# A change to a kernel

A Trainium2 kernel in raw Bass. Each change is traced through the code before it is run; then its result is given, and at the end why.

## The inputs

From the reference program:

~~~python
D_MODEL = 1024
BATCH = 1
SEQ = 256
DEPTH = 1
ATTN_HEAD_DIM = 64
ATTN_HEADS = D_MODEL // ATTN_HEAD_DIM
ATTN_KV_HEADS = ATTN_HEADS // 4
ATTN_GROUP = ATTN_HEADS // ATTN_KV_HEADS
WINDOW = 128
MLSTM_HEADS = 8
MLSTM_V_DIM = D_MODEL // MLSTM_HEADS
MLSTM_QK_DIM = MLSTM_V_DIM // 2
MLSTM_CHUNK = 64
CONV_WIDTH = 4
GATE_SOFTCAP = 15.0
D_FF = ((8 * D_MODEL // 3 + 127) // 128) * 128
FFN_RESIDUAL_WEIGHT = 0.5
NORM_EPS = 1e-6
SZ_AQ = ATTN_HEADS * ATTN_HEAD_DIM
SZ_AK = ATTN_KV_HEADS * ATTN_HEAD_DIM
SZ_AV = ATTN_KV_HEADS * ATTN_HEAD_DIM
SZ_MQ = MLSTM_HEADS * MLSTM_QK_DIM
SZ_MK = MLSTM_HEADS * MLSTM_QK_DIM
SZ_MV = MLSTM_HEADS * MLSTM_V_DIM
SZ_MO = MLSTM_HEADS * MLSTM_V_DIM
SZ_MI = MLSTM_HEADS
SZ_MF = MLSTM_HEADS
SZ_GATES = 2 * D_MODEL
F_OFFSET = SPLIT_POINTS[7]
IN_WIDTH = SPLIT_POINTS[8] + SZ_GATES
MEM_TOKENS = 256
EPS = 1e-6
GLA_HEADS = 4
GLA_DK = 64
GLA_DV = 128
GLA_GATE_RANK = 16
GLA_GATE_NORM = 16.0
GLA_CHUNK = 64
MLA_HEADS = 8
MLA_V = 64
def setup_inputs(seed=0):
    out = dict(first_inputs(seed))
    for name, value in second_inputs(seed + 1).items():
        if name != "x":
            out[name + "_2"] = value
    return out
def setup_inputs(seed=0):
    import zlib
    import numpy as np
    out = dict(_drawn_inputs(seed))
    spreads = {}
    factors = {'attn_sinks': 7.427,
     'mlstm_head_norm': 2.941,
     'norm_mix_2': 3.087,
     'gla_gate_b_2': 2.87,
     'gla_out_norm_2': 7.546,
     'mla_q_a_norm_2': 8.0,
     'mla_kv_a_norm_2': 8.0,
     'mla_q_norm_2': 8.0,
     'mla_k_norm_2': 8.0,
     'norm_xa_2': 8.0,
     'norm_mem_2': 8.0,
     'xa_q_norm_2': 8.0,
     'xa_k_norm_2': 8.0,
     'norm_ffn_2': 13.47,
     'ffn_conv_b_2': 18.749}
    for name, (base, spread) in spreads.items():
        noise = np.random.default_rng([zlib.crc32(name.encode()), seed]).standard_normal(out[name].shape)
        drawn = base * np.exp(spread * noise) if base else spread * noise
        out[name] = __import__('jax').numpy.asarray(drawn.astype(out[name].dtype))
    for name, factor in factors.items():
        out[name] = (out[name] * factor).astype(out[name].dtype)
    return out
~~~

## The kernel

This version passes the check below. Parts that the changes do not touch are left out, as marked.

~~~python
import numpy as np
import concourse.bass as bass
from concourse import mybir
from contextlib import ExitStack
P = 128
T = 256
TB = T // P
D = 1024
DC = D // P
FF = 2816
FC = FF // P
FP = FC // 2
# ... lines 13 to 17 left out
C_ID, C_ONE = 0, 128
# ... lines 19 to 97 left out
def build(nc, A, consts, out):
# ... lines 99 to 103 left out
    with ctx:
        def sb(name, shape, dt=f32, scope=ctx):
            return scope.enter_context(nc.sbuf_tensor(name, shape, dt))
        sems = {}
        def S(name):
            name = SHARED.get(name, (name, 0))[0]
            if name not in sems:
                sems[name] = ctx.enter_context(nc.semaphore("s_" + name))
            return sems[name]
        def signal(name, count):
            return S(name), SHARED.get(name, (name, 0))[1] + count
# ... lines 115 to 121 left out
        sq = sb("sq", [P, 4, 512])
# ... lines 123 to 193 left out
        with ExitStack() as sc:
            sigo = sb("sigo", [P, 8, T], scope=sc)
            gate = sb("gate", [P, 16, T], scope=sc)
            with ExitStack() as s2:
                aq = sb("aq", [P, 8, T], scope=s2)
                with ExitStack() as s3:
                    prob1 = sb("prob1", [P, 2, 4, T], scope=s3)
                    mv = sb("mv", [P, TB, 8, P + 1], scope=s3)
                    probT1 = sb("probT1", [P, 2, 512], scope=s3)
                    akd = sb("akd", [P, 4, T], scope=s3)
                    av = sb("av", [P, TB, 256], scope=s3)
# ... lines 205 to 266 left out
        Q = [ctx.enter_context(nc.psum_tensor(f"part{i}", [P, 512], f32)) for i in range(6)]
        ident = cst[:, C_ID:C_ID + P]
        ones = cst[:, C_ONE:C_ONE + P]
        eps = cst[:, C_EPS:C_EPS + 1]
        def col(n, lo=0, hi=P):
            return vec[lo:hi, n:n + 1]
# ... lines 273 to 279 left out
            return ap.rearrange("p (c t) -> p c t", c=2)
        qk = pad[:, :, 3:T + 3]
        X_BANKS = (Q[1], Q[2], Q[3], Q[5])
# ... lines 283 to 288 stand in the diff
        xtok = ytok
        yl = xn[:, :, :].rearrange("p c t -> p (c t)").rearrange("p (g f) -> p g f", g=2)[:, :, 512:1024]\
            .rearrange("p g (c t) -> p g c t", c=2)
# ... lines 292 to 300 left out
        def across(ap, n):
            return ap.rearrange("p (h a) -> p h a", a=1).broadcast_to([P, ap.shape[1], n])
# ... lines 303 to 346 left out
        def split_hi(act, s, i=0, only=None):
# ... lines 348 to 353 left out
            if s in EXTRA:
                slab_used(act, s - 2)
                todo = parts(EXTRA[s], wh, slot)
                for n, (d, r) in enumerate(todo):
                    ins = nc.scalar.activation(d, r, ACT.Copy)
# ... lines 359 to 361 left out
            for half, (a, b) in enumerate(halves(nk)):
# ... lines 363 to 368 left out
                nc.scalar.activation(wh[:, slot, a * nw:b * nw], raw[:, slot, a * nw:b * nw],
                                     ACT.Copy).then_inc(S("w_hi"), 1)
# ... lines 371 to 389 left out
        def _(sp):
            sp.dma_start(cst[:, 0:P], consts[:, 0:P]).then_inc(S("ident"), 16)
# ... lines 392 to 423 left out
            def gains_and_biases():
# ... lines 425 to 429 left out
                for v, name in rows:
                    n = A[name].shape[1] // P
# ... lines 432 to 435 left out
                for v, lo, n in ((V_BQ, I_AQ, 10), (V_BMQK, I_MQK, 8), (V_BMO, I_MO, 8), (V_BG, I_G, 16)):
                    todo.append((vraw[v:v + n, 0, :], b[lo:lo + n * P].rearrange("(c p) -> c p", p=P)))
# ... lines 438 to 535 left out
        def _(pe):
# ... lines 537 to 576 left out
            def norm_sums(st):
                pe.wait_ge(*signal(st + "_hs", 1))
                for b in range(TB):
                    ins = mm(Q[0][:, T + b:T + b + 1], sq[:, 0, b * P:(b + 1) * P], ones[:, 0:1],
                             start=b == 0, stop=True, skip_group_check=True)
                if st != "n5":
                    ins.then_inc(S(st + "_ss"), 1)
            def gained_sums():
                pe.wait_ge(*signal("n5_hs2", 1))
                for b in range(TB):
                    ins = mm(Q[0][:, T + 2 + b:T + 3 + b], xn[:, 0, b * P:(b + 1) * P], ones[:, 0:1],
                             start=False, stop=True, skip_group_check=True)
                ins.then_inc(S("n5_ss"), 1)
            def norm_everywhere(st):
                pe.wait_ge(*signal(st + "_hs", 1))
                mm(Q[0][:, 0:T], ones, sq[:, 0, 0:T], start=True, stop=True).then_inc(S(st + "_ss"), 1)
            def norm_spread(st):
                pe.wait_ge(*signal(st + "_rc", 1))
                last = 4 if st == "n5" else 2
                for n in range(last):
                    ins = mm(Q[0][:, n * P:(n + 1) * P], rcol[:, n:n + 1].broadcast_to([P, P]), ident,
                             start=n == 0, stop=n == last - 1, skip_group_check=True)
                ins.then_inc(S(st + "_sp"), 1)
            def rows_of_x():
                acc_freed(pe, ACC0["xo"] + 2)
                acc_freed(pe, ACC0["xo"] + 3)
                for b in range(TB):
                    for g in range(2):
                        for c in range(4):
                            ins = nc.tensor.transpose(Q[1 + 2 * b + g][:, c * P:(c + 1) * P],
                                                      xT[:, 4 * g + c, b * P:(b + 1) * P], ident)
# ... lines 608 to 615 left out
            def product(s, i, nk, n, xh, xl, k0=0, first=True, last=True, tokens=False,
                        before=None, stacked=False, part=None, used=(1, 1), nw=256, c0=0, narrow=None, high=None, own=False, low_last=False, ahead=None):
                o, slot = L[n % 2], s % 2
                for half, (ka, kb) in enumerate(halves(nk)):
# ... lines 620 to 626 left out
                    for sweep, k in [(sweep, k) for sweep in sweeps for k in range(ka, kb)]:
# ... lines 628 to 636 left out
                        if own and k == 0:
                            mm(o[0:32, 0:T], wh[:, slot, c0:c0 + 32], xh[:, k0, :], start=True, stop=True, skip_group_check=True)
                        if narrow is not None and narrow[0] == k:
                            mm(narrow[1][0:32, 0:T], wh[:, slot, k * nw + c0:k * nw + c0 + 32], xh[:, k0 + k, :],
                               start=True, stop=True, skip_group_check=True)
                        for m in range(2):
# ... lines 643 to 654 left out
                            for q in sweep:
# ... lines 656 to 658 left out
                                ins = mm(dst, a, b, start=st and q == 0, stop=en_ and q == sweep[-1], skip_group_check=True)
# ... lines 660 to 688 left out
            def last_columns(s, n):
                banks = (L[n % 2], Q[5])
                for r in range(2):
                    slot = (s + r) % 2
                    for half, (ka, kb) in enumerate(halves(11)):
# ... lines 694 to 697 left out
                        for k, m in order:
                            c, t = slice(k * 256, (k + 1) * 256), slice(m * P, (m + 1) * P)
                            xa, xb = hh[:, 11 * r + k, t], hl[:, 11 * r + k, t]
                            for q, (a, b) in enumerate(((xa, wh[:, slot, c]), (xb, wh[:, slot, c]), (xa, wl[:, slot, c]))):
                                ins = mm(banks[m][:, 0:T], a, b, start=r + k + q == 0, stop=r == 1 and k == 10 and q == 2,
                                         skip_group_check=True)
# ... lines 704 to 706 left out
            def feed_forward(up, down, st, between=None, tokens=False):
# ... lines 708 to 719 left out
                for q in range(4):
# ... lines 721 to 724 left out
                    for r in range(2):
                        if q == 0:
                            pe.wait_ge(*signal(up + "_hl", FP if r else 6))
                        product(s + 2 * q + r, 0, 11, n + q, hh, hl, k0=11 * r, first=r == 0, last=r == 1, tokens=tokens,
# ... lines 729 to 766 stand in the diff
                    mm(Q[0][:, 0:P], stmp[:, 0, 0:P], stmp[:, 0, 0:P], start=True, stop=True, skip_group_check=True)
            pe.wait_ge(*signal("warm", 1))
            turning(3)
            pe.wait_ge(*signal("ident", 16))
            pe.wait_ge(*signal("g1_in", 16))
            nc.tensor.transpose(Q[4][:, 0:8], g1raw[0:8, :], cst[0:8, C_ID:C_ID + 8]).then_inc(S("g1_ps"), 1)
            def transpose_in(src, st, banks, pieces=range(4)):
                for j in pieces:
                    for c in range(2):
                        for b in range(TB):
                            o = (c * TB + b) * P
                            k = 2 * j + c
                            ins = nc.tensor.transpose(banks[j][:, o:o + P], src[:, b, k * P:(k + 1) * P], ident)
# ... lines 780 to 803 left out
            for half, (ka, kb) in enumerate(halves(8)):
                lo_ready(pe, VALUES, 0, half)
                for k in range(ka, kb):
                    c = slice(k * GW, (k + 1) * GW)
                    for m in range(2):
                        t = slice(m * P, (m + 1) * P)
                        mm(banks[m][:, 0:GW], ah[:, k, t], wh[:, slot, c], start=k == 0, stop=False, skip_group_check=True)
                        mm(banks[m][:, 0:GW], al[:, k, t], wh[:, slot, c], start=False, stop=False, skip_group_check=True)
                        ins = mm(banks[m][:, 0:GW], ah[:, k, t], wl[:, slot, c], start=False, stop=k == 7, skip_group_check=True)
                ins.then_inc(S("w_used"), 1)
            def gate_rows():
                acc_freed(pe, ACC0["wkv"] + 1)
                for n_ in range(2):
                    for b in range(TB):
                        o = n_ * T + b * P
                        ins = nc.tensor.transpose(Q[5][0:8, o:o + P], gtok[:, b, 8 * n_:8 * n_ + 8], ident)
                ins.then_inc(S("if_T"), 1)
            def a_scores(u, h):
                g, blk = u // 2, u % 2
                p0, hd = 64 * (h % 2), 4 * g + h
# ... lines 824 to 832 stand in the diff
                    for b in range(TB):
                        o = 256 + (n * TB + b) * 8
                        ins = nc.tensor.transpose(Q[5][:, o:o + 8], row[0:8, b * P:(b + 1) * P], cst[0:8, C_ID:C_ID + 8])
                ins.then_inc(S("m_col"), 1)
            def m_scores(h):
                p0 = 64 * (h % 2)
                bank = Q[h % 6]
                for b in range(TB):
                    ks = qk[p0:p0 + 64, 4 + h // 2, b * P:(b + 1) * P]
                    qs = qk[p0:p0 + 64, h // 2, b * P:T]
                    ins = mm(bank[:, b * 256:b * 256 + T - b * P], ks, qs, start=b == 0, stop=True, skip_group_check=True)
                ins.then_inc(S("m_qkT"), 1)
            def m_scores_first():
                pe.wait_ge(*signal("m_qk", 1))
                pe.wait_ge(*signal("at_mx", 32))
                pe.wait_ge(*signal("at_pt", 8))
                pe.wait_ge(*signal("at_yo", 8))
# ... lines 850 to 855 left out
            def m_numerators(g):
# ... lines 857 to 859 left out
                for n, h in enumerate(M_HEADS[g]):
                    first, second = numer(g, 0)[:, n, :], numer(g, 1)[:, n, :]
                    mm(first, w0[:, h, 0:P], mv[:, 0, h, :], start=n == 0, stop=True, skip_group_check=True)
                    mm(second, w0[:, h, P:T], mv[:, 0, h, :], start=n == 0, stop=False, skip_group_check=True)
                    ins = mm(second, w1[:, h, :], mv[:, 1, h, :], start=False, stop=True, skip_group_check=True)
                ins.then_inc(S("m_num"), 1)
            def mlstm_hooks(m):
                u, odd = divmod(m, 2)
                if odd and u < 8:
# ... lines 869 to 873 left out
                        19: lambda k: (k == 2 and m_numerators(1), k == 5 and m_numerators(2))}.get(m)
            s, n = SLAB0["wmqk"], ACC0["wmqk"]
# ... lines 876 to 889 stand in the diff
                open_acc(ACC0["pa"] + k)
                product(SLAB0["pa"] + k, 0, 8, ACC0["pa"] + k, eh, el, before=normed_input("at") if k == 0 else None, own=k == 0,
                        narrow=(1, Q[5]) if k == 2 else None)
            def m_transposes():
                pe.wait_ge(*signal("m_y", 3))
                for j in range(4):
                    for c in range(2):
                        for b in range(TB):
                            o, h = (c * TB + b) * P, 2 * j + c
                            ins = nc.tensor.transpose(Q[j][:, o:o + P], mtok[:, b, h * P:(h + 1) * P], ident)
# ... lines 900 to 912 left out
            def key_sums():
                pe.wait_ge(*signal("la_sq", 1))
                for b in range(TB):
                    mm(Q[1][:, b:b + 1], sq[:, 2, b * P:(b + 1) * P], ones[:, 0:1], start=b == 0, stop=True,
                       skip_group_check=True)
                pe.wait_ge(*signal("kpe", 1))
                for b in range(TB):
                    ins = mm(Q[1][:, 64 + 32 * b:96 + 32 * b], kr[:, b * P:(b + 1) * P], cst[:, C_FOLD:C_FOLD + 32],
                             start=False, stop=True, skip_group_check=True)
                ins.then_inc(S("kv_ps"), 1)
            def query_sums():
                pe.wait_ge(*signal("kv_rd", 1))
                acc_freed(pe, ACC0["w2"] + 1)
                for c in range(2):
                    for b in range(TB):
                        ins = mm(Q[1][:, 2 + b:3 + b], sq[:, 3, c * T + b * P:c * T + (b + 1) * P], ones[:, 0:1],
                                 start=c + b == 0, stop=c == 1, skip_group_check=True)
                ins.then_inc(S("qs_ps"), 1)
            def gate_logits():
                acc_freed(pe, ACC0["w2"])
                pe.wait_ge(*signal("n5_gs", 1))
                for c in range(2):
                    ins = mm(Q[0][:, c * T:(c + 1) * T], w2g[:, c * P:(c + 1) * P], kr[:, :],
                             start=c == 0, stop=True, skip_group_check=True)
# ... lines 937 to 986 left out
            def head_transposes(i):
# ... lines 988 to 990 left out
                for h in range(4):
                    c = (4 * g + h) * 96
                    ins = nc.tensor.transpose(HEAD_BANKS[i][0:96, h * P:(h + 1) * P], (qt if i % 2 else kt)[:, b, c:c + 96], ident)
                ins.then_inc(S("kq_T"), 1)
            def ml_scores(u):
                g, blk = u // 2, u % 2
                pe.wait_ge(*signal("kq_in", 8 if g else 3 + blk))
                if u >= 1:
                    pe.wait_ge(*signal("ml_pt", u))
                for h in range(4):
                    ins = mm(Q[h % 2][:, (h // 2) * 256:(h // 2) * 256 + (blk + 1) * P],
                             qh[0:96, 4 * g + h, blk * P:(blk + 1) * P], kh[0:96, 4 * g + h, 0:(blk + 1) * P],
                             start=True, stop=True, skip_group_check=True)
                ins.then_inc(S("ml_sc"), 1)
            def ml_transposes(u):
                pe.wait_ge(*signal("ml_pn", u + 1))
                for b in range(u % 2 + 1):
                    for h in range(4):
                        ins = nc.tensor.transpose(Q[b][:, h * P:(h + 1) * P], prob2[:, u % 2, h, b * P:(b + 1) * P], ident)
                ins.then_inc(S("ml_tp"), 1)
            def ml_outputs(u):
                g, blk = u // 2, u % 2
                pe.wait_ge(*signal("ml_pt", u + 1))
                pe.wait_ge(*(signal("ml_yo", u) if u >= 1 else signal("kq_in", 8)))
                for pair in range(2):
                    for b in range(blk + 1):
                        for odd in range(2):
                            h = 2 * pair + odd
                            c = (4 * g + h) * 64
                            ins = mm(Q[4][64 * odd:64 * odd + 64, pair * P:(pair + 1) * P], vm[:, b, c:c + 64],
                                     probT2[:, b, h * P:(h + 1) * P], start=pair + b == 0, stop=b == blk, skip_group_check=True)
                ins.then_inc(S("ml_pv"), 1)
            def gl_scores():
                acc_freed(pe, ACC0["gg"] + 1)
                pe.wait_ge(*signal("kq_in", 8))
                for b in range(TB):
                    for c in range(2):
                        ins = nc.tensor.transpose(Q[5][:, b * 256 + c * P:b * 256 + (c + 1) * P], ke[:, c, b * P:(b + 1) * P], ident)
                ins.then_inc(S("gl_keT"), 1)
                acc_freed(pe, ACC0["gg"] + 2)
                for c in range(2):
                    for b in range(TB):
                        for e in range(2):
                            p0 = 64 * e
                            t = slice(b * P, (b + 1) * P)
                            ins = mm(Q[2 + e][:, c * 256 + b * P:c * 256 + (b + 1) * P], ki[p0:p0 + 64, c, t], qd[p0:p0 + 64, c, t],
                                     start=c == 0 and b == 0, stop=True, skip_group_check=True)
                ins.then_inc(S("gl_att"), 1)
            def gl_increment(k):
# ... lines 1040 to 1046 left out
                bank = (Q[5], Q[2], Q[3])[k]
                for c in range(2):
                    ins = mm(bank[:, c * 256:(c + 1) * 256], ketok[p0:p0 + 64, k // 2, c * P:(c + 1) * P],
                             gv[p0:p0 + 64, k // 2, c * 256:(c + 1) * 256], start=c == 0, stop=True, skip_group_check=True)
                ins.then_inc(S("gl_dS"), 1)
            def gl_outputs():
                pe.wait_ge(*signal("gl_S", 3))
                for e in range(2):
                    bank, p0 = (Q[5], Q[2])[e], 64 * e
                    for b in range(TB):
                        for c in range(2):
                            o, h = b * 256 + c * P, 2 * c + e
                            mm(bank[:, o:o + P], att[:, e, c * 256 + b * P:c * 256 + (b + 1) * P], gv[:, b, h * P:(h + 1) * P],
                               start=b + c == 0, stop=False, skip_group_check=True)
                    for k in range(1, 4):
                        r0 = 64 * (k % 2)
                        for c in range(2):
                            o = k // 2 * 256 + c * P
                            ins = mm(bank[r0:r0 + 64, o:o + P], qd[p0:p0 + 64, c, k * 64:(k + 1) * 64],
# ... lines 1066 to 1080 left out
            def at(*steps):
# ... lines 1082 to 1136 left out
            def xq_sums(r):
# ... lines 1138 to 1140 left out
                for c in range(2):
                    for b in range(TB):
                        h = 2 * r + c
                        ins = mm(Q[1][:, b * 4 + h:b * 4 + h + 1], sq[:, 2 + r, c * T + b * P:c * T + (b + 1) * P], ones[:, 0:1],
                                 start=r + c + b == 0, stop=True, skip_group_check=True)
                ins.then_inc(S("xq_ss"), 1)
            def xa_scores(u):
# ... lines 1148 to 1151 left out
                for h in range(4):
                    o = Q[2 + 2 * u + h // 2][:, (h % 2) * 256:(h % 2 + 1) * 256]
                    mm(o, xqh[:, h, c], xkh[:, h, :], start=h % 2 == 0, stop=False, skip_group_check=True)
                    mm(o, xql[:, h, c], xkh[:, h, :], start=False, stop=False, skip_group_check=True)
                    ins = mm(o, xqh[:, h, c], xkl[:, h, :], start=False, stop=h % 2 == 1, skip_group_check=True)
                ins.then_inc(S("xa_sc"), 1)
            def xa_transposes(u):
                pe.wait_ge(*signal("xa_pn", u + 1))
                for b in range(TB):
                    for h in range(4):
                        ins = nc.tensor.transpose(Q[2 + 2 * u + b][:, h * P:(h + 1) * P], prob2[:, u, h, b * P:(b + 1) * P], ident)
                ins.then_inc(S("xa_tp"), 1)
            def xa_outputs(pair):
                def term(v, x, first=False, last=False):
                    for c in range(2):
                        h = 2 * pair + c
                        for b in range(TB):
                            ins = mm(Q[pair][:, c * T:(c + 1) * T], v[:, b, h * P:(h + 1) * P], x[:, b, h, :],
                                     start=first and c + b == 0, stop=last and c + b == 2, skip_group_check=True)
# ... lines 1171 to 1192 left out
            product(s, 0, 8, n, mo, mlo, tokens=True, before=at((3, lambda: xq_sums(0)), (3, lambda: xq_sums(1)), (3, lambda: xa_scores(0)), (5, lambda: xa_scores(1))))
            open_acc(n + 1)
            product(s + 1, 0, 8, n + 1, mo, mlo, tokens=True, before=at((3, lambda: xa_transposes(0)), (4, lambda: xa_transposes(1)), (6, lambda: xa_outputs(0))))
# ... lines 1196 to 1210 left out
        def _(act):
            A_ = nc.scalar.activation
            def norm_part(st, g, ready, j, src=xT, xh=ah):
                ready(act, j)
                for c in (2 * j, 2 * j + 1):
                    ins = A_(xh[:, c, :], src[:, c, :], ACT.Copy, scale=col(g + c))
                ins.then_inc(S(st + "_hi"), 1)
                ins = A_(sq[:, j, :], pairs(src, j), ACT.Square, scale=1.0 / 32)
# ... lines 1219 to 1258 left out
            def feed_forward(up, down, st, conv=False, part=None, between=None):
                s, n = SLAB0[up], ACC0[up]
                def body(i, last):
# ... lines 1262 to 1282 left out
                    A_(rpair(hh, i), hid[:, :], ACT.Copy).then_inc(S(up + "_hh"), 1)
# ... lines 1284 to 1293 left out
                        between(q)
                    split_hi(act, s + 2 * q + 2)
                if st == "n3":
# ... lines 1297 to 1303 stand in the diff
                        w = units[u] * P
                        A_(prob[:, u % 2, h, 0:w], prob[:, u % 2, h, 0:w], ACT.Exp, bias=rmx[:, u % 2, h:h + 1],
                           scale=-1.0, accum_out=rsm[:, u % 2, h:h + 1]).then_inc(S(st + "_ex"), 1)
                    if sinks:
                        act.wait_ge(*signal(st + "_sk", u + 1))
# ... lines 1309 to 1318 stand in the diff
            def first_load(ka, kb, sem):
                act.dma_start(raw[:, 0, ka * 256:kb * 256].rearrange("p (k c) -> p k c", k=kb - ka),
                              gate1[:, ka:kb, 0:256]).then_inc(S(sem), 16)
            def first_split(ka, kb, sem):
                A_(wh[:, 0, ka * 256:kb * 256], raw[:, 0, ka * 256:kb * 256], ACT.Copy).then_inc(S(sem), 1)
# ... lines 1324 to 1332 left out
            def first_hi(j):
                act.wait_ge(*signal("x_ps", j + 1))
                for c in range(2):
                    ins = A_(ah[:, 2 * j + c, :], X_BANKS[j][:, c * T:(c + 1) * T], ACT.Copy, scale=col(V_FFN1 + 2 * j + c))
# ... lines 1337 to 1348 left out
            A_(wh[:, 1, 0:1024], raw[:, 1, 0:1024], ACT.Copy).then_inc(S("w_hi"), 1)
# ... lines 1350 to 1361 left out
            def copies_and_sines(q):
                if q == 0:
                    for j in range(4):
                        A_(pairs(xT, j), X_BANKS[j][:, :], ACT.Copy).then_inc(S("x_ok"), 1)
# ... lines 1366 to 1392 left out
            def m_squares(g):
                act.wait_ge(*signal("m_num", g + 1))
                h0, n = M_HEADS[g][0], len(M_HEADS[g])
# ... lines 1396 to 1402 stand in the diff
                split_hi(act, s_mix + m + 1)
                if not odd and u < 8:
                    exps(u)
# ... lines 1406 to 1409 left out
                if odd and u < 8:
                    transposed(u)
                if m == 1:
# ... lines 1413 to 1415 left out
                    A_(ti[:, T:512], Q[5][0:8, T:512], ACT.Tanh, bias=bif[:, 3:4], scale=1.0 / 15).then_inc(S("if_use"), 1)
                    act.wait_ge(*signal("if_use", 1))
# ... lines 1418 to 1420 left out
                elif m == 8:
                    act.wait_ge(*signal("m_colr", 1))
# ... lines 1423 to 1428 left out
                elif m == 17:
                    act.wait_ge(*signal("at_yo", 8))
                    for j in range(4):
                        A_(pairs(eh, j), pairs(aq, j), ACT.Copy).then_inc(S("at_hi"), 1)
# ... lines 1433 to 1443 left out
            for j in range(4):
                act.wait_ge(*signal("mo_y", j + 1))
                A_(pairs(bh, j), pairs(xn, j), ACT.Copy).then_inc(S("mo_hi"), 1)
            split_hi(act, s + 4)
            s = SLAB0["pm"]
            for k in range(4):
                split_hi(act, s + k + 1)
                act.wait_ge(*signal("mg", k + 1))
                A_(pairs(ch, k), mgs[:, :], ACT.Copy).then_inc(S("mg_hi"), 1)
            updating("wo", lambda j: norm_part("n3", V_FFN2, from_accs("wo"), j))
            def memory_hi(q):
# ... lines 1455 to 1461 left out
                elif q < 3:
                    for j in (2 * q - 2, 2 * q - 1):
                        act.wait_ge(*signal("mem_ps", j + 1))
                        for c in range(2):
                            ins = A_(mo[:, 2 * j + c, :], Q[2 + j][:, c * T:(c + 1) * T], ACT.Copy, scale=col(V_MEM + 2 * j + c))
# ... lines 1467 to 1471 left out
            A_(cqh[:, 2, :], L[n % 2][:, 0:T], ACT.Copy, scale=col(V_KVA))
            act.wait_ge(*signal("n5_ps", 3))
            A_(sq[:, 2, 0:T], L[n % 2][:, 0:T], ACT.Square, scale=P ** -0.5).then_inc(S("la_sq"), 1)
# ... lines 1475 to 1487 left out
            for c in range(2):
                A_(cqh[:, c, :], L[n % 2][:, c * T:(c + 1) * T], ACT.Copy, scale=col(V_QA + c))
            A_(sq[:, 3, :], L[n % 2][:, :], ACT.Square, scale=1.0 / 16).then_inc(S("lq_sq"), 1)
            act.wait_ge(*signal("n5_sp", 1))
            act.wait_ge(*signal("n5_rs", 1))
            A_(std[:, 0:T], Q[0][:, T:512], ACT.Copy).then_inc(S("n5_gs"), 1)
            def key_squares(j):
# ... lines 1495 to 1498 left out
                A_(sq[:, j // 2, j % 2 * 256:j % 2 * 256 + 256].rearrange("p (h e) -> p h e", h=4), by_head(Q[2 + j][:, :], 4)[:, :, 0:64],
# ... lines 1500 to 1506 left out
            def values_in(j):
                b, g = j % 2, j // 2
                A_(by_head(vm[:, b, g * 256:(g + 1) * 256], 4), by_head(Q[2 + j][:, :], 4)[:, :, 64:P], ACT.Copy,
                   scale=akv[:, b:b + 1]).then_inc(S("vm"), 1)
            def heads_in(i):
                b, g = i // 2 % 2, i // 4
                act.wait_ge(*signal("kq_T", (1, 3, 2, 4)[i] if i < 4 else i + 1))
                bank = (Q[0], Q[1], Q[4], Q[5], Q[2], Q[3], Q[4], Q[5])[i]
                x = by_head(bank[0:96, :], 4)
                if i % 2:
                    ins = A_(qh[0:96, 4 * g:4 * g + 4, b * P:(b + 1) * P], x, ACT.Copy)
                else:
                    ins = A_(kh[0:96, 4 * g:4 * g + 4, b * P:(b + 1) * P], x, ACT.Copy, scale=gk1[0:96, :])
                ins.then_inc(S("kq_in"), 1)
            def token_out(name, k, dst, scale, func=ACT.Copy):
# ... lines 1522 to 1532 left out
            def ml_transposed(u):
# ... lines 1534 to 1536 left out
                for b in range(u % 2 + 1):
                    ins = A_(probT2[:, b, :], Q[b][:, :], ACT.Copy)
# ... lines 1539 to 1589 left out
            A_(ketok[:, :, :].rearrange("p b c -> p (b c)"), Q[5][:, :], ACT.Copy).then_inc(S("gl_ketok"), 1)
# ... lines 1591 to 1600 left out
            for b in range(TB):
                act.wait_ge(*signal("gl_o", b + 1))
                A_(sq[:, b, :], (Q[5], Q[2])[b][:, :], ACT.Square).then_inc(S("gl_sq"), 1)
# ... lines 1604 to 1606 left out
            def xk_squares(r):
                acc_freed(act, ACC0["xk"] + r)
                A_(sq[:, 2 + r, :], xkt[:, r, :], ACT.Square).then_inc(S("xk_sq"), 1)
# ... lines 1610 to 1612 left out
            def xk_in(r, bank):
                act.wait_ge(*signal("xk_T", r + 1))
                A_(pairs(xkh, r), bank[:, :], ACT.Copy, scale=col(V_XK)).then_inc(S("xk_in"), 1)
# ... lines 1616 to 1647 left out
            def xq_squares(r):
                n = ACC0["xq"] + r
                slab_used(act, SLAB0["xq"] + r)
                A_(pairs(xqh, r), L[n % 2][:, :], ACT.Copy, scale=col(V_XQ)).then_inc(S("xq_hi"), 1)
# ... lines 1652 to 1654 left out
                A_(sq[:, 2 + r, :], L[n % 2][:, :], ACT.Square).then_inc(free_sem(n), 1)
# ... lines 1656 to 1660 left out
            def xa_transposed(u):
                act.wait_ge(*signal("xa_tp", u + 1))
                for b in range(TB):
                    A_(xph[:, b, :, u * P:(u + 1) * P], by_head(Q[2 + 2 * u + b][:, :], 4), ACT.Copy).then_inc(S("xa_ph"), 1)
# ... lines 1665 to 1686 left out
            for j in range(2):
                act.wait_ge(*signal("xa_pv", j + 1))
                A_(pairs(mh, j), Q[j][:, :], ACT.Copy).then_inc(S("xo_hi"), 1)
# ... lines 1690 to 1696 left out
            def rows_in(q):
                if q == 0:
                    for k in range(2):
                        act.wait_ge(*signal("res_ps", 2 * k + 1))
                        A_(xtok[:, k, 0:512], Q[1 + 2 * k][:, :], ACT.Copy).then_inc(S("rows_a"), 1)
            feed_forward("f3u", "f3d", "n8", conv=True, between=rows_in)
        @block.vector
        def _(dve):
# ... lines 1705 to 1852 left out
            def attention(st, units, prob, scale, mask, yout, sink=None):
                def maxima(u):
                    dve.wait_ge(*signal(st + "_sc", u + 1))
                    if u >= 2:
# ... lines 1857 to 1863 stand in the diff
                        dve.wait_ge(*signal(st + "_mx", 4 * u + 4))
                        g = u // 2
                        V.tensor_tensor(rs2[:, u % 2, :], rmx[:, u % 2, :], nsink[:, 4 * g:4 * g + 4], SUB)\
                            .then_inc(S(st + "_sk"), 1)
                def divide(u):
                    w = units[u] * P
                    dve.wait_ge(*signal(st + "_ex", 4 * u + 4))
                    if sink:
                        dve.wait_ge(*signal(st + "_se", u + 1))
                        link(V.tensor_tensor(rsm[:, u % 2, :], rsm[:, u % 2, :], rs2[:, u % 2, :], ADD))
                    link(V.reciprocal(rin[:, u % 2, :], rsm[:, u % 2, :]))
# ... lines 1875 to 1883 stand in the diff
            dve.wait_ge(*signal("g1_ps", 1))
            V.tensor_copy(vec[:, 0:8], Q[4][:, 0:8]).then_inc(S("g1_ok"), 1)
            dve.wait_ge(*signal("g1_ok", 1))
# ... lines 1887 to 1956 left out
            straight("wq", 4, with_bias("wq", lambda k: aq[:, 2 * k:2 * k + 2, :], V_BQ), st="n2")
# ... lines 1958 to 1971 left out
            for b in range(TB):
                V.tensor_scalar(gtok[:, b, :], banks[b][:, 256:GW], rcol[:, b:b + 1], None, MUL)
# ... lines 1974 to 1983 stand in the diff
                sink=lambda u, h: nsink[:, 4 * (u // 2) + h:4 * (u // 2) + h + 1])
            conv_in = with_bias("wmqk", lambda k: pad[:, 2 * k:2 * k + 2, 3:T + 3], V_BMQK)
# ... lines 1986 to 2055 left out
            for m in range(MIX):
                u, odd = divmod(m, 2)
                if not odd and u < 8:
                    maxima(u)
# ... lines 2060 to 2067 stand in the diff
                    conv_in(m // 2, m % 2)
                elif m < 8:
                    values_out(m - 4)
# ... lines 2071 to 2075 left out
                elif m == 6:
                    dve.wait_ge(*signal("m_col", 1))
                    V.tensor_copy(cols[:, :, :, :].rearrange("p n b h -> p (n b h)"), Q[5][:, 256:288]).then_inc(S("m_colr"), 1)
                    dve.wait_ge(*signal("m_colr", 1))
# ... lines 2080 to 2084 left out
                elif m == 18:
                    lows("at", aq, eh, el, 4)
# ... lines 2087 to 2185 left out
            for j in range(4):
                dve.wait_ge(*signal("k_sq", j + 1))
                sums(ssk[:, j % 2, j // 2 * 4:j // 2 * 4 + 4], sq[:, j // 2, j % 2 * 256:j % 2 * 256 + 256], 4).then_inc(S("k_ss"), 1)
# ... lines 2189 to 2221 left out
            def by_token(t, lo, hi):
                return t[:, :, lo:hi].rearrange("p b (a e) -> p b a e", a=1).broadcast_to([P, TB, 8, hi - lo])
# ... lines 2224 to 2248 left out
            def ml_maxima(u):
                g, blk = u // 2, u % 2
# ... lines 2251 to 2266 left out
            def ml_leave(u):
                g, blk = u // 2, u % 2
                dve.wait_ge(*signal("ml_pv", u + 1))
                V.tensor_copy(yl[:, g, :, blk * P:(blk + 1) * P], two_t(Q[4][:, 0:256])).then_inc(S("ml_yo"), 1)
# ... lines 2271 to 2277 left out
            def gl_state(k):
                dve.wait_ge(*signal("gl_dS", k + 1))
                bank = (Q[5], Q[2], Q[3])[k]
# ... lines 2281 to 2298 left out
            def gl_normed():
                for e in range(2):
                    dve.wait_ge(*signal("gl_sq", e + 1))
                    sums(gss[:, e, :], sq[:, e, :], 4).then_inc(S("gl_ss"), 1)
# ... lines 2303 to 2482 left out
        def _(pool):
            G = nc.gpsimd
            def norm_pairs(st):
                for j in range(1, 4):
# ... lines 2487 to 2491 left out
                    G.tensor_tensor(sq[:, 0, :], sq[:, 0, :], sq[:, j, :], ADD).then_inc(S(st + "_ps"), 1)
# ... lines 2493 to 2501 left out
            def norm_halves(st):
                pool.wait_ge(*signal(st + "_ps", 3))
                G.tensor_tensor(sq[:, 0, 0:T], sq[:, 0, 0:T], sq[:, 0, T:512], ADD).then_inc(S(st + "_hs"), 1)
# ... lines 2505 to 2516 left out
            def m_exponents(part):
                if part == 0:
                    pool.wait_ge(*signal("rows_in", 16))
                    pool.wait_ge(*signal("m_colr", 1))
# ... lines 2521 to 2574 left out
~~~

## The check

Each version is built for the chip and then run in the instruction-level simulator with its race detector on. The run must end, and the outputs must be finite and agree with the reference within bounds. A version can fail by a data race, a semaphore race, a deadlock, NaN or inf, wrong values, a read of memory that it has not written, or a refusal by the build. The simulator fills memory that was never written with NaN and refuses most reads of bytes that still belong to an earlier tile.

## Change 1, to the kernel above

~~~diff
--- before.py
+++ after.py
@@ -283,6 +283,12 @@
         w0 = xn
         mtok = sq[:, :, :].rearrange("p a t -> p (a t)").rearrange("p (b f) -> p b f", b=TB)
         rows = nc.dram_tensor("rows", (1, 8 * T), f32, kind="Internal").ap()
+        AT_T = ((Q[2],), (Q[0], Q[1]))
+        def at_bank(u, h):
+            bank = Q[h % 2] if u % 2 else Q[2 + h % 2]
+            return bank[:, h // 2 * 256:h // 2 * 256 + (u % 2 + 1) * P]
+        def at_turned(u, b):
+            return probT1[:, b, :] if u % 2 else sq[:, 3, :]
         M_HEADS = ((0, 1, 2), (3, 4, 5), (6, 7))
         M_BANKS = ((Q[2], Q[3]), (Q[4], Q[5]), (Q[0], Q[1]))
         ytok = xn[:, :, :].rearrange("p c t -> p (c t)").rearrange("p (b f) -> p b f", b=TB)
@@ -729,38 +735,33 @@
                                 narrow=(1, Q[0]) if (st, q, r) in (("n1", 0, 1), ("n3", 1, 0)) else None)
                         if between is not None:
                             between(q, r)
-            def attention(st, units, scores, prob, probT, values, outputs):
-                def do_scores(u):
-                    if u >= 1:
-                        pe.wait_ge(*signal(st + "_mx", 4 * u))
-                    for hh_ in range(4):
-                        q, k = scores(u, hh_)
-                        w = k.shape[1]
-                        ins = mm(Q[hh_ % 2][:, (hh_ // 2) * 256:(hh_ // 2) * 256 + w], q, k,
-                                 start=True, stop=True, skip_group_check=True)
-                    ins.then_inc(S(st + "_sc"), 1)
+            def attention(scores, values):
+                def do_scores(g):
+                    if g >= 1:
+                        pe.wait_ge(*signal("at_pt", 2 * g))
+                    for u in (2 * g, 2 * g + 1):
+                        for h in range(4):
+                            q, k = scores(u, h)
+                            ins = mm(at_bank(u, h), q, k, start=True, stop=True, skip_group_check=True)
+                        ins.then_inc(S("at_sc"), 1)
                 def do_transposes(u):
-                    if u >= 1:
-                        pe.wait_ge(*signal(st + "_pt", u))
-                    pe.wait_ge(*signal(st + "_pn", 4 * u + 4))
-                    for b in range(units[u]):
-                        for hh_ in range(4):
-                            ins = nc.tensor.transpose(Q[2 + b][:, hh_ * P:(hh_ + 1) * P],
-                                                      prob[:, u % 2, hh_, b * P:(b + 1) * P], ident)
-                    ins.then_inc(S(st + "_tp"), 1)
-                def do_outputs(u):
-                    pe.wait_ge(*signal(st + "_pt", u + 1))
-                    if u >= 2:
-                        pe.wait_ge(*signal(st + "_yo", u - 1))
-                    bank = Q[4 + u % 2]
-                    for lo, hi, o0, hs in outputs:
-                        for b in range(units[u]):
-                            v = values(u, b, hs[0])
-                            x = probT[:, b, :].rearrange("p (h q) -> p h q", h=4)[:, hs[0]:hs[-1] + 1:max(1, (hs[-1] - hs[0])), :] \
-                                if len(hs) > 1 else probT[:, b, hs[0] * P:(hs[0] + 1) * P]
-                            ins = mm(bank[lo:hi, o0:o0 + P * len(hs)], v, x, start=b == 0 and o0 == 0,
-                                     stop=b == units[u] - 1, skip_group_check=True)
-                    ins.then_inc(S(st + "_pv"), 1)
+                    pe.wait_ge(*signal("at_pn", 4 * u + 4))
+                    for b in range(u % 2 + 1):
+                        for h in range(4):
+                            ins = nc.tensor.transpose(AT_T[u % 2][b][:, h * P:(h + 1) * P],
+                                                      prob1[:, u % 2, h, b * P:(b + 1) * P], ident)
+                    ins.then_inc(S("at_tp"), 1)
+                def do_outputs(g):
+                    pe.wait_ge(*signal("at_pt", 2 * g + 2))
+                    if g >= 1:
+                        pe.wait_ge(*signal("at_yo", 2 * g))
+                    for u in (2 * g, 2 * g + 1):
+                        for b in range(u % 2 + 1):
+                            for odd in range(2):
+                                x = at_turned(u, b).rearrange("p (h q) -> p h q", h=4)[:, odd:odd + 3:2, :]
+                                ins = mm(Q[4][64 * odd:64 * odd + 64, u % 2 * 256:u % 2 * 256 + 256], values(u, b), x,
+                                         start=u % 2 + b == 0, stop=b == u % 2, skip_group_check=True)
+                        ins.then_inc(S("at_pv"), 1)
                 return do_scores, do_transposes, do_outputs
             def turning(n):
                 for _ in range(n):
@@ -824,9 +825,7 @@
                 return (aq[p0:p0 + 64, hd // 2, blk * P:(blk + 1) * P],
                         akd[p0:p0 + 64, g, 0:(blk + 1) * P])
             at_scores, at_transposes, at_outputs = attention(
-                "at", [1, 2] * 4, a_scores, prob1, probT1,
-                lambda u, b, h: av[:, b, (u // 2) * 64:(u // 2 + 1) * 64],
-                [(0, 64, 0, [0, 2]), (64, P, 0, [1, 3])])
+                a_scores, lambda u, b: av[:, b, (u // 2) * 64:(u // 2 + 1) * 64])
             def m_columns():
                 pe.wait_ge(*signal("m_gm", 1))
                 for n, row in enumerate((ai, gm)):
@@ -876,14 +875,10 @@
             pe.wait_ge(*signal("keys", 1))
             for m in range(MIX):
                 u, odd = divmod(m, 2)
-                if not odd and u < 8:
-                    at_scores(u)
-                if not odd and 1 <= u <= 8:
-                    if u == 2:
-                        pe.wait_ge(*signal("if_use", 1))
-                    if u == 4:
-                        pe.wait_ge(*signal("m_colr", 1))
-                    at_outputs(u - 1)
+                if m % 4 == 0 and m < 16:
+                    at_scores(m // 4)
+                if m % 4 == 0 and 4 <= m <= 16:
+                    at_outputs(m // 4 - 1)
                 open_acc(n + m)
                 product(s + m, 0, 8, n + m, ah, al, tokens=4 <= m < 8, before=mlstm_hooks(m))
             def attention_projection(k):
@@ -1297,7 +1292,7 @@
                     split_hi(act, s + 9, only=0)
                 if part is not None:
                     part(3)
-            def attention(st, units, prob, probT, sinks=False):
+            def attention(st, units, prob, sinks=False):
                 def exps(u):
                     for h in range(4):
                         act.wait_ge(*signal(st + "_mx", 4 * u + h + 1))
@@ -1309,10 +1304,10 @@
                         A_(rs2[:, u % 2, :], rs2[:, u % 2, :], ACT.Exp).then_inc(S(st + "_se"), 1)
                 def transposed(u):
                     act.wait_ge(*signal(st + "_tp", u + 1))
-                    if u >= 1:
-                        act.wait_ge(*signal(st + "_pv", u))
+                    if u >= 2:
+                        act.wait_ge(*signal(st + "_pv", u // 2 * 2))
                     for b in range(units[u]):
-                        ins = A_(probT[:, b, :], Q[2 + b][:, :], ACT.Copy)
+                        ins = A_(at_turned(u, b), AT_T[u % 2][b][:, :], ACT.Copy)
                     ins.then_inc(S(st + "_pt"), 1)
                 return exps, transposed
             gate1 = A["ffn1_w_gate"][0].rearrange("(k p) c -> p k c", p=P)
@@ -1396,7 +1391,7 @@
                 for b in range(TB):
                     ins = A_(by_head(mtok[:, b, h0 * P:(h0 + n) * P], n), numer(g, b)[:, :, 0:P], ACT.Square)
                 ins.then_inc(S("m_sq"), 1)
-            exps, transposed = attention("at", [1, 2] * 4, prob1, probT1, sinks=True)
+            exps, transposed = attention("at", [1, 2] * 4, prob1, sinks=True)
             s_mix = SLAB0["wmqk"]
             for m in range(MIX):
                 u, odd = divmod(m, 2)
@@ -1857,7 +1852,7 @@
                         dve.wait_ge(*signal(st + "_tp", u - 1))
                     w = units[u] * P
                     for h in range(4):
-                        V.tensor_tensor_reduce(out=prob[:, u % 2, h, 0:w], in0=Q[h % 2][:, (h // 2) * 256:(h // 2) * 256 + w],
+                        V.tensor_tensor_reduce(out=prob[:, u % 2, h, 0:w], in0=at_bank(u, h),
                                                in1=mask(units[u]), scale=-scale, scalar=sink(u, h) if sink else 3.0e38,
                                                op0=ADD, op1=MIN, accum_out=rmx[:, u % 2, h:h + 1]).then_inc(S(st + "_mx"), 1)
                     if sink:
@@ -1875,9 +1870,9 @@
                     for h in range(4):
                         V.tensor_scalar(prob[:, u % 2, h, 0:w], prob[:, u % 2, h, 0:w], rin[:, u % 2, h:h + 1], None, MUL)\
                             .then_inc(S(st + "_pn"), 1)
-                def leave(u):
-                    dve.wait_ge(*signal(st + "_pv", u + 1))
-                    yout(u, Q[4 + u % 2]).then_inc(S(st + "_yo"), 1)
+                def leave(g):
+                    dve.wait_ge(*signal(st + "_pv", 2 * g + 2))
+                    yout(g).then_inc(S(st + "_yo"), 2)
                 return maxima, divide, leave
             V.memset(stmp[:, 0, 0:P], 1.0).then_inc(S("warm"), 1)
             V.memset(vv[:, 2:3], EPS).then_inc(S("first_eps"), 1)
@@ -1974,10 +1969,9 @@
             for b in range(TB):
                 ins = V.scalar_tensor_tensor(av[:, b, :], banks[b][:, 0:256], rcol[:, b:b + 1], bav[:, :], MUL, ADD)
             ins.then_inc(free_sem(n + 1), 1)
-            def y_first(u, bank):
-                g, blk = u // 2, u % 2
-                return V.tensor_copy(aq[:, 2 * g:2 * g + 2, blk * P:(blk + 1) * P],
-                                     bank[:, 0:256].rearrange("p (c q) -> p c q", c=2))
+            def y_first(g):
+                return V.tensor_copy(aq[:, 2 * g:2 * g + 2, :].rearrange("p c (b q) -> p c b q", b=TB),
+                                     Q[4][:, :].rearrange("p (b c q) -> p c b q", b=TB, c=2))
             maxima, divide, leave = attention(
                 "at", [1, 2] * 4, prob1, 0.125,
                 lambda b: cst[:, C_OWN:C_OWN + P] if b == 1 else cst[:, C_PREV:C_PREV + 256], y_first,
@@ -2060,8 +2054,8 @@
                 split_lo(dve, s_mix + m + 1)
                 if not odd and u < 8:
                     divide(u)
-                if not odd and 1 <= u <= 8:
-                    leave(u - 1)
+                if m % 4 == 0 and 4 <= m <= 16:
+                    leave(m // 4 - 1)
                 if m == 0:
                     dve.wait_ge(*signal("pad0", 1))
                 if m < 4:
~~~

### Trace

1. The hunks, in order.
- Shared helpers: `AT_T`, `at_bank` (even units in Q[2]/Q[3], odd units in Q[0]/Q[1]) and `at_turned` (even units in `sq[:, 3, :]`, odd units in `probT1`).
- PE `attention`: scores and outputs now run per group g, two units at a time. Transposes go to `AT_T`, and all outputs go to Q[4]. The `at_mx` wait in scores and the `at_pt` wait in transposes are removed.
- PE call site: new arguments.
- PE loop: scores at m = 0, 4, 8, 12 and outputs at m = 4, 8, 12, 16. The `if_use` and `m_colr` waits are removed.
- ACT: `probT` argument dropped. `transposed` waits for `at_pv >= u // 2 * 2` and copies `AT_T` into `at_turned`.
- DVE: `maxima` reads `at_bank`. `leave(g)` waits for `at_pv >= 2g+2` and adds 2 to `at_yo`. `y_first(g)` copies all of Q[4]. `leave` runs at m = 4, 8, 12, 16.

2. Schedule by hand. PE runs scores(0) at m=0. The hooks at odd m with u < 8 have their body left out, and they are the only visible place for `at_transposes(u)`, at m = 2u+1. At m=4 come scores(1) and outputs(0); at m=16, outputs(3). DVE runs maxima(u) and divide(u) at m=2u. ACT runs exps(u) at m=2u and transposed(u) at m=2u+1. Final counts are `at_sc` 8, `at_pv` 8, `at_pt` 8, `at_mx` 32 and `at_yo` 4×2 = 8. These match the waits in `m_scores_first` and the ACT wait at m=17.

3. Score shapes. For u=0, h=2: Q[2][:, 256:384], with a k of width 128. For u=1, h=3: Q[1][:, 256:512], with a k of width 256. Each matmul is a single write with `start=True`. The Trainium skill, "PSUM — Partial Sum Buffer", states that such a flag clears bits and leaves data, so h=0 survives h=2. Even heads use row tile p0=0 and odd heads p0=64. The consecutive banks are Q2, Q3, Q2, Q3, Q0, Q1, Q0, Q1, so each bank receives only one row tile.

4. Is a deadlock possible? Scores(1) at PE m=4 needs `at_pt >= 2`, from transposed(1) at ACT m=3. That needs `at_tp >= 2` from PE m=3, which needs `at_pn >= 8` from divide(1) at DVE m=2. Maxima(2) at DVE m=4 needs `at_sc >= 3`, given at the head of PE m=4. Transposed(2) at ACT m=5 needs `at_pv >= 2`, given at PE m=4. Outputs(1) at m=8 needs `at_pt >= 4` (ACT m=7) and `at_yo >= 2` (DVE m=4). Outputs(3) needs `at_pt >= 8` (ACT m=15) and `at_yo >= 6` (DVE m=12). Every wait points to an earlier trip, so no cycle forms.

5. Do transposes overwrite scores still being read? Transposes(0) write Q[2] after `at_pn >= 4`. Divide(0) waits for `at_ex >= 4`, and exps(0) waits for `at_mx` up to 4, which is incremented by the DVE reads of Q[2]/Q[3]. Transposes(1) write Q[0] and Q[1] after `at_pn >= 8`, which by the same chain follows `at_mx >= 8`. For u=7 the value is `at_pn >= 32`. This chain also replaces the removed `at_pt` wait: transposes(u) follow divide(u), maxima(u) and `at_sc >= u+1`, and scores(g) waited for `at_pt >= 2g`, the ACT copies that last read these banks.

6. Do scores(g) overwrite banks in use, with the `at_mx` wait gone? Scores(1) write Q[0] to Q[3] after `at_pt >= 2`. That increment sits on the last copy of transposed(1), and the PSUM page calls the ScalarE queue strict FIFO. Upstream, `at_pt >= 2` needs `at_tp >= 2`, `at_pn >= 8` and `at_mx >= 8`, so all DVE reads of group 0 scores are complete. For g=3 the wait is `at_pt >= 6`, with the same chain.

7. Bank conflicts between concurrent units. ACT transposed(0) reads Q[2] while DVE maxima(1) reads Q[0]/Q[1]: different banks. ACT transposed(1) reads Q[0]/Q[1], and maxima(2) cannot start before `at_sc >= 3`, which follows `at_pt >= 2`. Exps and divide touch only SBUF.

8. Q[4] outputs. For g, unit 2g: b=0, odd=0 writes partitions 0:64, columns 0:256, with `start=True`, and odd=1 writes partitions 64:128, also with `start=True`. These are different quadrants. Unit 2g+1 writes columns 256:512 with `start=False`. At b=0 the bits there were cleared by the two starts over the whole bank and are overwritten; at b=1 they accumulate. No other shown writer reaches Q[4] between these matmuls. `values` is [128, 64] and x is [128, 2, 128], giving 64×256. `leave(g)` waits for `2g+2`, so DVE never reads Q[4] while the second unit is being written. Outputs(g+1) wait for `at_yo >= 2g+2`.

9. Layout of `y_first`. A Q[4] column is blk·256 + c·128 + q, which is `(b c q)`. Column half c=0 holds heads 0 and 1, and c=1 holds heads 2 and 3, split by partition half. The destination `aq[:, 2g+c, blk·128+q]` matches `hd // 2` and `p0` in `a_scores`. Both operands are [128, 2, 2, 128], with one PSUM input. The overwritten queries of group g were read by scores(g), whose completion precedes `at_pv >= 2g+2` through `at_sc`, `at_mx`, `at_pn`, `at_tp` and `at_pt`.

10. The new use of `sq[:, 3, :]`. ACT writes it in transposed(0) before outputs(0) reads it under `at_pt >= 2`. The rewrite in transposed(2) waits for `at_pv >= 2`, and transposed(6) waits for 6. `probT1` is rewritten at u=3 under `at_pv >= 2`. The earlier user is `norm_part`, whose squares are read by POOL in `norm_pairs`; the st="n2" norm feeds `aq` before any score, but those waits are left out. The later alias is `mtok`, where `sq[:, 3, :]` is `mtok[:, 1, 512:1024]`, heads 4 to 7. `m_squares(1)` writes heads 4 and 5 there after `m_num >= 2`, which is given by matmuls issued at PE m=19. The last read is outputs(3) at m=16. The Trainium skill, "TensorE: Matmul & The Clock Gate", states that matmuls complete in program order, so that increment comes after the read. Whether any other code uses `sq[:, 3]` in trips 1 to 16 is not visible.

11. The removed `if_use` and `m_colr` waits. They stood before outputs of odd units into Q[5], and outputs no longer touch Q[5]. Did `if_use` also guard `m_columns`, which writes Q[5][:, 256:288] over columns that the Tanh reads? `m_columns` waits for `m_gm`, whose producer is left out. PE also waits for `at_tp`-linked progress: `at_pn >= 8` at m=3 needs exps(1) at ACT m=2, which follows `act.wait_ge(*signal("if_use", 1))` at ACT m=1. Any `m_columns` issued from m=3 on is therefore ordered, and its hook position is not printed. The next shown Q[5] writer, `m_scores`, follows `at_yo >= 8`, which DVE gives at m=16, after its own `m_colr` wait at m=6.

12. Weighing. No printed line gives a race, a deadlock, a bad count or a wrong layout. The riskiest new access is the reuse of `sq[:, 3, :]`, closed within attention by `act.wait_ge(*signal(st + "_pv", u // 2 * 2))`. After it come the first scores into Q[2]/Q[3], whose earlier readers are partly in omitted lines. The forecast is a pass, with a data race from omitted code as the remaining risk.

Verdict before the run: it passes the check (chance of passing: 71 in 100).

### Result

The version passed the check. It also gave the right result on a Trainium2 chip.

## Why change 1 passed

A near version failed with a data race:

~~~text
PsumBankConflict: PSUM bank conflict (core 0): DVE READ(part4) and the earlier PE WRITE(part4) both use PSUM bank 6, partitions 0-31, and nothing orders them: the earlier instruction is PE instruction #2136 and engine DVE is only synchronized with PE instructions through #2133.
Prior Instruction I-2011 :  PE Matmult out=[dt.float32@part4_set+256:[[512, 64], [1, 256]]] in=[dt.float32@probT1_set+512:[[1024, 128], [256, 2], [1, 128]], dt.float32@av_set+256:[[512, 128], [1, 64]]] start_tensor_calc=False stop_tensor_calc=True tile_size=(128, 64) tile_position=(0, 0) 
[cut]
~~~

From that version to this one:

~~~diff
--- before.py
+++ after.py
@@ -1871,7 +1871,7 @@
                         V.tensor_scalar(prob[:, u % 2, h, 0:w], prob[:, u % 2, h, 0:w], rin[:, u % 2, h:h + 1], None, MUL)\
                             .then_inc(S(st + "_pn"), 1)
-                def leave(u):
-                    dve.wait_ge(*signal(st + "_pv", u + 1))
-                    yout(u, Q[4][:, u % 2 * 256:u % 2 * 256 + 256]).then_inc(S(st + "_yo"), 1)
+                def leave(g):
+                    dve.wait_ge(*signal(st + "_pv", 2 * g + 2))
+                    yout(g).then_inc(S(st + "_yo"), 2)
                 return maxima, divide, leave
             V.memset(stmp[:, 0, 0:P], 1.0).then_inc(S("warm"), 1)
@@ -1970,8 +1970,7 @@
                 ins = V.scalar_tensor_tensor(av[:, b, :], banks[b][:, 0:256], rcol[:, b:b + 1], bav[:, :], MUL, ADD)
             ins.then_inc(free_sem(n + 1), 1)
-            def y_first(u, bank):
-                g, blk = u // 2, u % 2
-                return V.tensor_copy(aq[:, 2 * g:2 * g + 2, blk * P:(blk + 1) * P],
-                                     bank.rearrange("p (c q) -> p c q", c=2))
+            def y_first(g):
+                return V.tensor_copy(aq[:, 2 * g:2 * g + 2, :].rearrange("p c (b q) -> p c b q", b=TB),
+                                     Q[4][:, :].rearrange("p (b c q) -> p c b q", b=TB, c=2))
             maxima, divide, leave = attention(
                 "at", [1, 2] * 4, prob1, 0.125,
@@ -2057,6 +2056,5 @@
                     divide(u)
                 if m % 4 == 0 and 4 <= m <= 16:
-                    leave(u - 2)
-                    leave(u - 1)
+                    leave(m // 4 - 1)
                 if m == 0:
                     dve.wait_ge(*signal("pad0", 1))
~~~

The change moves the outputs of both units of a group into the single bank `Q[4]`, at columns `u % 2 * 256`. The rule that decides the case comes from the Trainium skill, "PSUM — Partial Sum Buffer": two engines on one bank and quadrant collide even when their columns differ, so the guard goes by bank.

The near version broke this rule. Its `leave(u)` waited for `at_pv >= u + 1`, so for an even unit DVE could read columns 0:256 after the first increment, while PE still wrote the odd unit at 256:512. The message names that write: I-2011, into `part4_set+256` from `probT1_set+512`, with `stop_tensor_calc=True`, which is the `b == 1` matmul on partitions 0:64. DVE was synchronized through #2133 and the write is #2136. That fits the even unit's last matmul followed by the odd unit's first three. The message is cut before the read. The synchronization point and the diff, which changes only `leave`, `y_first` and the calls of `leave`, identify it as the even unit's `y_first` copy.

This version waits with `dve.wait_ge(*signal(st + "_pv", 2 * g + 2))`, the increment on the group's last matmul, and copies the whole bank once. `then_inc(S(st + "_yo"), 2)` keeps the total at 4×2 = 8, and `pe.wait_ge(*signal("at_yo", 2 * g))` holds the next group's writes until that copy is complete.

The trace in hindsight. The forecast was right. Step 8 decided it: "`leave(g)` waits for `2g+2`" is the line whose weaker form failed in the near version. Step 4 is false where it says that every wait points to an earlier trip: transposed(1) at ACT m=3 waits on PE m=3, and maxima(2) at DVE m=4 waits on PE m=4. Its conclusion that no cycle forms held, since the run ended. Step 12 ranked the reuse of `sq[:, 3, :]` as riskiest and did not list the `Q[4]` read, which is where the near version failed.

Step 2 placed `at_transposes(u)` in omitted hook lines, and step 4 built on that. Steps 10 and 11 rested on omitted waits. The pass settles these doubts for the simulator's check: no race was reported on `sq[:, 3, :]`, on Q[5] without the `if_use` and `m_colr` waits, or on the first scores into Q[2]/Q[3].

To carry over. When a change packs outputs that had separate PSUM banks into column halves of one bank, check that the reader's wait covers every matmul into that bank and quadrant that is not itself held until the read is complete, not only the last matmul into its own columns. Then recount the release semaphore that holds the next writes to the bank.
